# A change to a kernel

A Trainium2 kernel in raw Bass. Each change is traced through the code before it is run; then its result is given, and at the end why.

## The inputs

From the reference program:

~~~python
D_MODEL = 1024
BATCH = 1
SEQ = 256
DEPTH = 2
GRID_W = 64
CTX_LEN = 256
N_MIXERS = 2
N_ATTN_LAYERS = (DEPTH + 1) // 2
N_POOL_LAYERS = DEPTH // 2
N_MOD = 6
N_HEADS = 8
HEAD_DIM = 64
V_DIM = 2 * HEAD_DIM
ROPE_THETA = 10000.0
Q_BLOCK = 128
POOL_WINDOWS = (2, 4, 8, 16)
N_POOL_GROUPS = 4
POOL_GROUP_DIM = D_MODEL // N_POOL_GROUPS
N_EXPERTS = 32
N_EXPERT_GROUPS = 4
EXPERTS_PER_GROUP = N_EXPERTS // N_EXPERT_GROUPS
TOP_K = 2
D_EXPERT = D_MODEL // 2
MOE_BLOCK = 256
NORM_EPS = 1e-6
kernel_name = 'hybrid_diffattn_pool_moe_dit'
_drawn_inputs = setup_inputs
def setup_inputs(seed: int = 0) -> dict:
    key = jax.random.key(seed)
    ks = jax.random.split(key, 26)
    f32 = jnp.float32
    D = D_MODEL
    G = POOL_GROUP_DIM
    def nrm(k, shape, scale):
        return jax.random.normal(k, shape, f32) * scale
    return {
        'x': nrm(ks[0], (BATCH, SEQ, D), 1.0),
        'c': nrm(ks[1], (BATCH, D), 1.0),
        'ctx': nrm(ks[2], (BATCH, CTX_LEN, D), 1.0),
        'c_ctx': nrm(ks[3], (D,), 1.0),
        'ada_w': nrm(ks[4], (DEPTH, D, N_MOD * D), 0.5 * D ** -0.5),
        'ada_b': nrm(ks[5], (DEPTH, N_MOD * D), 0.01),
        'norm1_g': 1.0 + nrm(ks[6], (DEPTH, D), 0.05),
        'norm2_g': 1.0 + nrm(ks[7], (DEPTH, D), 0.05),
        'attn_w_in': nrm(ks[8], (N_ATTN_LAYERS, D, 3 * D), D ** -0.5),
        'attn_w_out': nrm(ks[9], (N_ATTN_LAYERS, N_HEADS * V_DIM, D), (N_HEADS * V_DIM) ** -0.5),
        'attn_q_gain': 1.0 + nrm(ks[10], (N_ATTN_LAYERS, HEAD_DIM), 0.05),
        'attn_k_gain': 1.0 + nrm(ks[11], (N_ATTN_LAYERS, HEAD_DIM), 0.05),
        'attn_lq1': nrm(ks[12], (N_ATTN_LAYERS, HEAD_DIM), 0.1),
        'attn_lk1': nrm(ks[13], (N_ATTN_LAYERS, HEAD_DIM), 0.1),
        'attn_lq2': nrm(ks[14], (N_ATTN_LAYERS, HEAD_DIM), 0.1),
        'attn_lk2': nrm(ks[15], (N_ATTN_LAYERS, HEAD_DIM), 0.1),
        'attn_sub_gain': 1.0 + nrm(ks[16], (N_ATTN_LAYERS, V_DIM), 0.05),
        'pool_w_in': nrm(ks[17], (N_POOL_LAYERS, D, D), D ** -0.5),
        'pool_w_group': nrm(ks[18], (N_POOL_LAYERS, N_POOL_GROUPS, G, G), G ** -0.5),
        'pool_scale': 1.0 + nrm(ks[19], (N_POOL_LAYERS, D), 0.1),
        'pool_w_out': nrm(ks[20], (N_POOL_LAYERS, D, D), D ** -0.5),
        'router_w': nrm(ks[21], (D, N_EXPERTS), D ** -0.5),
        'router_b': nrm(ks[22], (N_EXPERTS,), 0.01),
        'moe_w_gate': nrm(ks[23], (DEPTH, N_EXPERTS, D, D_EXPERT), D ** -0.5),
        'moe_w_up': nrm(ks[24], (DEPTH, N_EXPERTS, D, D_EXPERT), D ** -0.5),
        'moe_w_down': nrm(ks[25], (DEPTH, N_EXPERTS, D_EXPERT, D), D_EXPERT ** -0.5),
    }
def setup_inputs(seed=0):
    import zlib
    import numpy as np
    out = dict(_drawn_inputs(seed))
    spreads = {}
    factors = {'attn_q_gain': 5.665, 'attn_lq2': 8.0, 'router_b': 3.139}
    for name, (base, spread) in spreads.items():
        noise = np.random.default_rng([zlib.crc32(name.encode()), seed]).standard_normal(out[name].shape)
        drawn = base * np.exp(spread * noise) if base else spread * noise
        out[name] = jnp.asarray(drawn.astype(out[name].dtype))
    for name, factor in factors.items():
        out[name] = (out[name] * factor).astype(out[name].dtype)
    return out
~~~

## The kernel

This version passes the check below. Parts that the changes do not touch are left out, as marked.

~~~python
import math
from contextlib import ExitStack
import numpy as np
import concourse.bass as bass
# ... lines 5 to 10 stand in the diff
AX = mybir.AxisListType.X
P = 128
D = 1024
KC = D // P
SEQ = 256
NT = SEQ // P
HEADS, HD = 8, 64
EPS = 1e-6
LAM_INIT = 0.8 - 0.6 * math.exp(-0.3 * 0)
SCALE = HD ** -0.5
NE, NG, PER_G = 32, 4, 8
FF = 512
SLOTS = 64
OVER = (2 * SEQ) // (SLOTS + 1)
# ... lines 25 to 27 left out
HALF = SEQ
# ... lines 29 to 48 left out
LATE = (8, 11)
# ... lines 50 to 66 left out
    half = HD // 2
# ... lines 68 to 77 left out
def program(nc, x_d, ctx_d, ada_w, ada_b, w_in, w_out, pool_in, pool_grp, pool_out, router_w,
            w_gate, w_up, w_down, vec_d, row_d, const_d, rope_d, inv_n_d, out_d):
    stack = ExitStack()
    with stack:
        def sb(name, n, dt=F32):
            return stack.enter_context(nc.sbuf_tensor(name, [P, n], dt))
        def sem(name):
# ... lines 85 to 90 stand in the diff
        HT = KQH[:, 6144:10240]
        TMP = sb("TMP", 2048)
# ... lines 93 to 100 left out
        PS = stack.enter_context(nc.psum_tensor("PS", [P, 8, 512], F32))
        def bank(i, n=1):
            return PS[:, i, :] if n == 1 else PS[:, i:i + n, :].rearrange("p b n -> p (b n)")
# ... lines 104 to 107 left out
        x_sb = X[:, :].rearrange("p (t d) -> p t d", t=NT)
# ... lines 109 to 113 left out
        acc_of = {3: ring[:, work + 6144:work + 7168], 5: ring[:, work + 3072:work + 4096], 7: ring[:, work + 5120:work + 6144]}
# ... lines 115 to 132 left out
        hT = HT[:, :].rearrange("p (k t) -> p k t", k=KC)
        oT = HT[:, 2048:4096].rearrange("p (h t) -> p h t", h=HEADS)
        h2T = HT[:, 2048:4096].rearrange("p (k t) -> p k t", k=KC)
        gate_row = [TMP[:, 0:1024], TMP[:, 1024:2048], HT[:, 0:1024], HT[:, 1024:2048]]
        kT = KT[:, :].rearrange("p (h t) -> p h t", h=HEADS)
        qT = QT[:, :].rearrange("p (h t) -> p h t", h=HEADS)
        xn = KT[:, 0:2048].rearrange("p (t d) -> p t d", t=NT)
        slot = [ring[:, 12288 * i:12288 * (i + 1)] for i in range(3)]
        gu_w = [s[:, 0:8192].rearrange("p (a k f) -> p a k f", k=KC, a=2) for s in slot]
        dn_w = [s[:, 8192:12288].rearrange("p (c n) -> p c n", c=4) for s in slot]
# ... lines 143 to 148 stand in the diff
        part_lg = QT[:, 1792:2048]
        rbias2 = rope_g[:, 256:288]
        x_cols = [x_sb[:, t, :].rearrange("p (q k) -> p k q", k=KC) for t in range(NT)]
        sg = HT[:, 2048:2304].rearrange("p (t n) -> p t n", t=NT)
        t_sb = HT[:, 2560:3072]
# ... lines 154 to 160 stand in the diff
        route = sb("route", 20)
        pos, gate, pcur, dpos, dpos2 = (route[:, 4 * i:4 * i + 4] for i in range(5))
        first_slot = HT[:, 2304:2304 + NE + 8].bitcast(I32)
# ... lines 164 to 168 left out
        acc_of |= {8: QT[:, 512:1536], 11: TMP[:, 1024:2048]}
        late_w = {n: ap.rearrange("p (k n) -> p k n", k=4) for n, ap in (((8, 0), slot[1][:, 0:4096]), ((8, 1), KT),
                                                                      ((11, 0), slot[0][:, 8192:12288]), ((11, 1), slot[0][:, 8192:12288]))}
        pool_w = slot[2][:, 0:8192].rearrange("p (k n) -> p k n", k=KC)
# ... lines 173 to 179 stand in the diff
        inv_n = TMP[:, 0:1024].rearrange("p (g t) -> p g t", g=4)
        ss0, ms0 = stat[:, 0:4], stat[:, 4:8]
        ssn, msn = stat[:, 12:14], stat[:, 14:16]
# ... lines 183 to 189 left out
            return stat[:, 2 * (u % 4) + m:2 * (u % 4) + m + n]
        oss, oms = stat[:, 18:34], stat[:, 34:50]
# ... lines 192 to 197 stand in the diff
            return 0
        def bias_col(i):
            l, p = divmod(i, 6)
            c = V_ADA + 8 * (4 * l + COL_PARTS.index(p))
            return vec[:, c:c + 8]
        const_in, rows_in, vec_in, x_in, ctx_in = (sem(n) for n in ("const_in", "rows_in", "vec_in", "x_in", "ctx_in"))
        rw_in, bias0_in, bias1_in = sem("rw_in"), sem("bias0_in"), sem("bias1_in")
        late_in = [sem(f"late_in_{half}") for half in range(2)]
        unit_in = [[sem(f"unit_in_{u}_{half}") for half in range(2)] for u in range(3)]
        w_in_s = {n: sem(f"w{n}_in") for n in "vqo"}
        chain = sem("chain")
        zeroed, minus_half, silu_c, lam_sum, lam_exp = (sem(n) for n in ("zeroed", "minus_half", "silu_c", "lam_sum", "lam_exp"))
        ss_ready, ms_ready, pow_done, xn0_ready = (sem(n) for n in ("ss_ready", "ms_ready", "pow_done", "xn0_ready"))
        mod_mm, mod_raw, mod_fin, mod_used, ada_acc = (sem(n) for n in ("mod_mm", "mod_raw", "mod_fin", "mod_used", "ada_acc"))
        xt_x, xt_c, h_x, h_c = (sem(n) for n in ("xt_x", "xt_c", "h_x", "h_c"))
# ... lines 213 to 219 stand in the diff
            sem(n) for n in ("pin_in", "pout_in", "invn_in", "u_done", "up_ready", "d_ready", "y1_done", "y1_ready", "po_done"))
        diag_in, spread_in, spread_mm, spread_used = (sem(n) for n in ("diag_in", "spread_in", "spread_mm", "spread_used"))
        out_stored, borders = sem("out_stored"), sem("borders")
        class Layer:
            def __init__(self, l):
                self.l = l
                self.gu_in = [sem(f"gu_in{l}_{i}") for i in range(3)]
                self.gu2_in = [sem(f"gu2_in{l}_{i}") for i in range(3)]
                self.gu_half = sem(f"gu_half{l}")
                self.dn_in = [sem(f"dn_in{l}_{i}") for i in range(3)]
                (self.slots_known, self.picked, self.chosen, self.sg_ready, self.xg_done, self.xs_v, self.xs_a, self.xw_ready, self.gu_done,
                 self.silu_done, self.h_ready, self.tr_done, self.t_ready, self.dn_done, self.y_v, self.acc_done) = (
                    sem(f"{n}{l}") for n in ("slots_known", "picked", "chosen", "sg_ready", "xg_done", "xs_v", "xs_a", "xw_ready", "gu_done",
                                             "silu_done", "h_ready", "tr_done", "t_ready", "dn_done", "y_v", "acc_done"))
                self.ov_in, self.ov_pe, self.ov_act, self.ov_dve, self.ov_xw, self.ov_acc = (sem(f"ov_{n}{l}") for n in ("in", "pe", "act", "dve", "xw", "acc"))
# ... lines 235 to 240 left out
        def _(sp):
            def rows_of(w, c0, n):
                return w.rearrange("(k p) n -> p k n", p=P)[:, :, c0:c0 + n]
            def load_expert(L, e, s, freed=False):
                for part in range(2):
                    if freed:
                        sp.wait_ge((L.gu_half, L.gu_done)[part], e - 2)
                    for a, w in enumerate((w_gate, w_up)):
                        sp.dma_start(gu_w[s][:, a, 4 * part:4 * part + 4, :],
                                     w[L.l, e].rearrange("(p k) f -> p k f", p=P)[:, 4 * part:4 * part + 4, :]
                                     ).then_inc((L.gu_in, L.gu2_in)[part][s], 16)
# ... lines 252 to 255 left out
            sp.dma_start(x_sb, x_d[0].rearrange("(t p) d -> p t d", p=P)).then_inc(x_in, 16)
            def load_columns(i, half, u):
                sp.dma_start(unit(u)[:, :, 512 * half:512 * half + 512],
                             rows_of(ada_w[i // 6], D * (i % 6) + 512 * half, 512)).then_inc(unit_in[u][half], 16)
# ... lines 260 to 262 left out
            def load_rows(i, part, u):
                w = ada_w[i // 6, 512 * part:512 * part + 512, D * (i % 6):D * (i % 6) + D]
                sp.dma_start(unit(u)[:, 4 * part:4 * part + 4, :], w.rearrange("(k p) n -> p k n", p=P)).then_inc(unit_in[u][part], 16)
            def load_late(i, part):
                w = ada_w[i // 6, 512 * part:512 * part + 512, D * (i % 6):D * (i % 6) + D]
                sp.dma_start(late_w[i, part], w.rearrange("(k p) n -> p k n", p=P)).then_inc(late_in[part], 16)
# ... lines 269 to 309 left out
            for L in layers:
# ... lines 311 to 315 left out
                if L.l == 0:
# ... lines 317 to 322 left out
                    sp.dma_start(pout_w, rows_of(pool_out[0], 0, D)).then_inc(pout_in, 16)
# ... lines 324 to 337 left out
                if L.l == 0:
                    L1 = layers[1]
                    sp.wait_ge(L.acc_done, 4)
                    sp.dma_start(TMP[:, 0:1024], inv_n_d[0].partition_broadcast(P)).then_inc(invn_in, 16)
# ... lines 342 to 351 left out
        def _(pool):
            nc.gpsimd.memset(mhalf[:, :], -0.5).then_inc(minus_half, 1)
            pool.wait_ge(minus_half, 1)
            def inverse_root(n, ap):
                pool.wait_ge(ms_ready, n + 1)
                nc.gpsimd.tensor_tensor(ap, ap, mhalf[:, 0:ap.shape[1]], ALU.pow).then_inc(pow_done, 1)
            inverse_root(0, ms0[:, 0:2])
            inverse_root(1, ms0[:, 2:4])
            for n in range(6):
                inverse_root(2 + n, msk)
            for g in range(4):
                inverse_root(8 + g, oms[:, 4 * g:4 * g + 4])
            def windows(L):
# ... lines 365 to 367 left out
                def copy_window(slot0, b):
                    return nc.gpsimd.tensor_copy(xw[b], KQH[:, bass.ds(slot0 + xd0, 4096)].rearrange("p (k n) -> p k n", k=KC)[:, :, 0:SLOTS])
                def window(e, b):
                    return copy_window(first_of(e), b)
                pool.wait_ge(L.slots_known, 1)
                firsts = [first_of(e) for e in (1, 2)]
                pool.wait_ge(L.xs_v, 8)
                pool.wait_ge(L.xs_a, 8)
                for e, slot0 in zip((1, 2), firsts):
                    copy_window(slot0, e % 2).then_inc(L.xw_ready, 1)
                with pool.Fori(0, (NE - 3) // 2) as it:
# ... lines 379 to 385 left out
                with pool.If(n_ov > 0):
                    pool.wait_ge(L.gu_done, NE)
                    with pool.Fori(0, OVER) as i:
# ... lines 389 to 399 stand in the diff
            mm, tr = nc.tensor.matmul, nc.tensor.transpose
            def ada_mm(i, u):
                if i == 0:
                    pe.wait_ge(silu_c, 1)
                else:
                    pe.wait_ge(mod_used, TURN[i])
                for half in range(2):
                    pe.wait_ge(unit_in[u][half], 16 * UNIT_LOADS[u].index(i) + 16)
                    for c in range(2):
                        for j in range(4):
                            k = 2 * j + c
                            ins = mm(PS[32 * j:32 * j + 32, half, :], ccols[:, 32 * k:32 * k + 32],
# ... lines 412 to 433 left out
            def fin_start(i):
                pe.wait_ge(ada_acc, 14 + 2 * LATE.index(i) if i in LATE else 2 * (i - 1))
                pe.wait_ge(mod_used, TURN[i])
# ... lines 437 to 615 left out
            def norm_transpose():
                stay_busy(7, 7)
                pe.wait_ge(xn_ready, 4)
                for k in range(KC):
                    if k >= 4:
                        pe.wait_ge((h2_v, h2_a)[k % 2], (k - 4) // 2 + 1)
                    for t in range(NT):
                        ins = tr(PS[:, 4 + k % 4, P * t:P * t + P], xn[:, t, P * k:P * k + P], ident)
                    ins.then_inc(nt_tr, 1)
                pe.wait_ge(h2_v, 4)
                pe.wait_ge(h2_a, 4)
            def turn_tokens(n):
                for t in range(NT):
                    pe.wait_ge(x_upd, 4 * n + 2 * t + 2)
# ... lines 630 to 633 left out
            def route_products(L):
# ... lines 635 to 649 left out
                ada_fin(LATE[L.l])
                pe.wait_ge(rt_sel, L.l + 1)
                chosen = t2(rt(8))
                mm(PS[:, 3, 0:32], ones, chosen[:, 0, :], start=True, stop=False)
                mm(PS[:, 3, 0:32], ones, chosen[:, 1, :], start=False, stop=True).then_inc(rt_cnt, 1)
                mm(PS[:, 2, 0:32], ones, chosen[:, 1, :], start=True, stop=False)
                mm(PS[:, 2, 0:32], tri, chosen[:, 0, :], start=False, stop=True)
                mm(PS[:, 2, 32:64], tri, chosen[:, 1, :], start=True, stop=True).then_inc(rt_cnt, 1)
                stay_busy(2, 7)
            def add_zero(last):
                z = ccols[:, :].bitcast(BF16)
# ... lines 661 to 672 stand in the diff
                        ins = mm(PS[64 * f:64 * f + 64, 4, :], xs[:, k, 0:SLOTS],
                                 gu_w[s][:, :, k, 256 * f:256 * f + 256], start=k == 0, stop=k == KC - 1)
                return ins
            def transposes(s2):
                if s2 is not None:
                    for t in range(NT):
                        tr(PS[:, 5, P * t:P * t + P], s2[:, t, :], ident)
                for c in range(2):
                    ins = tr(PS[:, 5, 256 + P * c:256 + P * c + P], h_sb[:, P * c:P * c + P], ident)
                return ins
# ... lines 683 to 690 left out
            def combine(L, y, done=None):
                for f in range(2):
                    pe.wait_ge(L.y_v, y + f + 1)
                    for t in range(NT):
                        ins = mm(bank(2 * t + f), t_sb[:, P * t:P * t + P], y_sb[:, 512 * f:512 * f + 512], start=False,
# ... lines 696 to 698 left out
            def combine_overflow():
                for t in range(NT):
                    for f in range(2):
                        mm(bank(2 * t + f), t_sb[:, P * t:P * t + P], y_sb[:, 512 * f:512 * f + 512], start=False, stop=False,
# ... lines 703 to 716 stand in the diff
                gate_up(L.slot(0), dense, range(4)).then_inc(L.gu_half, 1)
                pe.wait_ge(L.gu2_in[L.slot(0)], 32)
# ... lines 719 to 732 stand in the diff
                pe.wait_ge(L.xw_ready, 1)
# ... lines 734 to 736 left out
                pe.wait_ge(L.xs_a, 8)
                pe.wait_ge(mod_used, TURN[LATE[L.l]] + 1)
                add_zero(False)
                def step(e, c, it, last=False):
                    n = c + 1
                    pe.wait_ge(L.h_ready, e + 1)
                    if c % 2 == 0:
                        pe.wait_ge(L.sg_ready, 3 * it + (c // 2 + 1))
                    transposes(None if c % 2 else sg).then_inc(L.tr_done, 1)
# ... lines 746 to 765 left out
                with pe.If(n_ov > 0):
                    with pe.Fori(0, OVER) as i:
                        with pe.If(i < n_ov):
# ... lines 769 to 772 left out
                            transposes(sg).then_inc(L.ov_pe, 1)
# ... lines 774 to 814 left out
        def _(act):
            A = nc.scalar.activation
# ... lines 817 to 840 left out
            def mod_copy(i):
# ... lines 842 to 844 left out
                for half in range(2):
                    act.wait_ge(mod_mm, 2 * n + half + 1)
                    nc.scalar.copy(modraw[:, 512 * half:512 * half + 512], bank(half)).then_inc(mod_raw, 1)
            first_copies(1)
            act.wait_ge(mod_used, 2)
            for k in range(KC):
                act.wait_ge(xt_c, k + 1)
                A(hT[:, k, 256:512], PS[:, 2 + k % 2, 0:256], ACT.Identity, bias=col(2, 1)[:, k:k + 1],
                  scale=col(2, 0)[:, k:k + 1]).then_inc(h_c, 1)
            act.wait_ge(lam_sum, 1)
            A(lam_s, lam_s, ACT.Exp).then_inc(lam_exp, 1)
            for g, p in ((0, 2), (1, 5)):
                act.dma_start(gate_row[g], ada_b[0, D * p:D * (p + 1)].partition_broadcast(P)).then_inc(bias0_in, 16)
# ... lines 858 to 865 left out
            def exponentials(u):
# ... lines 867 to 870 left out
                for m in range(2):
                    ins = A(probs[:, b, m, :], bank(score_bank(u) + m), ACT.Exp, bias=ust(b, 2 + m),
                            scale=SCALE, accum_out=ust(b, 4 + m))
                ins.then_inc(exp_done, 1)
            def outputs(g):
                act.wait_ge(o_tr, g + 1)
                A(oT[:, 4 * (g % 2):4 * (g % 2) + 4, P * (g // 2):P * (g // 2) + P],
                  bank((2, 2, 0, 1)[g]).rearrange("p (j n) -> p j n", j=4), ACT.Identity,
                  scale=vec[:, V_SUB:V_SUB + 1]).then_inc(oT_ready, 1)
            for n in range(10):
# ... lines 881 to 883 left out
                src = bank(4 + 2 * (n % 2), 2)
                if n >= 6:
                    nc.scalar.copy(vals[:, n - 6, :], src).then_inc(proj_used, 1)
                else:
# ... lines 888 to 890 left out
                    act.wait_ge(proj_used, n + 1)
# ... lines 892 to 899 stand in the diff
            exponentials(1)
            def output_copy(u):
# ... lines 902 to 906 left out
                A(o_sb[:, u % 8, :], PS[:, 3, 0:128], ACT.Identity, scale=inv_z(u, 0)).then_inc(o_ready, 1)
                if u >= 1:
                    act.wait_ge(o_ready, 2 * u)
                A(PS[:, 3, 128:256], PS[:, 3, 0:128], ACT.Square, scale=inv_z(u, 0),
                  accum_out=oss[:, u:u + 1]).then_inc(o_ready, 1)
            for u in range(16):
# ... lines 913 to 915 left out
                nc.scalar.copy(wT[:, u % 2].rearrange("p c n -> p (c n)"), bank(2)).then_inc(wT_ready, 1)
# ... lines 917 to 927 left out
            act.wait_ge(mod_used, 10)
            def square_tokens(n, t):
                act.wait_ge(x_upd, 4 * n + (t + 3 if n == 1 else 2 * t + 2))
                if n or t:
                    act.wait_ge(ssn_ready, 2 * n + t)
                A(bank(2 * t, 2), x_sb[:, t, :], ACT.Square, accum_out=ssn[:, t:t + 1]).then_inc(ssn_ready, 1)
            def norm_part():
                for t in range(NT):
                    square_tokens(1, t)
                for k in range(1, KC, 2):
                    act.wait_ge(nt_tr, k + 1)
                    A(h2T[:, k, :], PS[:, 4 + k % 4, 0:256], ACT.Identity, bias=col(1, 1)[:, k:k + 1],
# ... lines 940 to 946 stand in the diff
                    nc.scalar.copy(h2T[:, 4 * q:4 * q + 4, P * t:P * t + P], PS[:, 4 + b, :].rearrange("p (k n) -> p k n", k=4)).then_inc(xr_a, 1)
                square_tokens(n, 1)
                act.wait_ge(rt_part, L.l + 1)
# ... lines 950 to 962 stand in the diff
                    spread(L, 0, k)
# ... lines 964 to 972 stand in the diff
                        act.wait_ge(L.tr_done, e + 1)
# ... lines 974 to 977 left out
                    if not last:
                        act.wait_ge(L.gu_done, e + 2)
                        act.wait_ge(L.h_ready, e + 1)
                        A(silu_sb, PS[:, 4, 0:256], ACT.Silu).then_inc(L.silu_done, 1)
# ... lines 982 to 988 left out
                with act.If(n_ov > 0):
                    with act.Fori(0, OVER) as i:
                        with act.If(i < n_ov):
                            act.wait_ge(L.ov_pe, 2 * i + 1)
                            A(silu_sb, PS[:, 4, 0:256], ACT.Silu).then_inc(L.ov_act, 1)
                            act.wait_ge(L.ov_pe, 2 * i + 2)
                            nc.scalar.copy(t_sb, bank(5)).then_inc(L.ov_act, 1)
                    act.wait_ge(L.ov_acc, 1)
            route_part(layers[0])
# ... lines 998 to 1003 stand in the diff
                if b < 2:
# ... lines 1005 to 1008 left out
            for q in range(8):
                act.wait_ge(y1_done, q + 1)
                A(y1T[:, q, :], PS[:, 4 + q % 4, 0:256], ACT.Identity, scale=vec[:, V_PS + q:V_PS + q + 1]).then_inc(y1_ready, 1)
            route_part(layers[1])
            experts(layers[1])
            for n, q in enumerate((0, 2, 1, 3)):
                t, half = q // 2, slice(512 * (q % 2), 512 * (q % 2) + 512)
                act.wait_ge(x_upd, 12 + n + 1)
                act.dma_start(out_d[0, P * t:P * t + P, half], x_sb[:, t, half]).then_inc(out_stored, 16)
            act.wait_ge(out_stored, 64)
        @block.vector
        def _(dve):
# ... lines 1021 to 1032 left out
            def first_norm(a, src, dst):
                dve.wait_ge(ss_ready, 2 * a + 2)
                V.tensor_scalar(ms0[:, 2 * a:2 * a + 2], ss0[:, 2 * a:2 * a + 2], 1.0 / D, EPS, ALU.mult, ALU.add).then_inc(ms_ready, 1)
                dve.wait_ge(pow_done, a + 1)
# ... lines 1037 to 1059 left out
            def mod_use(i):
                l, p = divmod(i, 6)
                dve.wait_ge(mod_fin, TURN[i] + 1)
# ... lines 1063 to 1071 stand in the diff
                if i in PE_BLOCKS:
                    for m in range(who):
                        ins = V.reduce_sum(nt_tmp[:, 8 * m:8 * m + 8], parts[:, :, :, m], AX)
                    link(ins)
                q = COL_PARTS.index(p)
# ... lines 1077 to 1089 left out
                ins.then_inc(mod_used, 1)
            def accumulate_late(i, part, weights):
                n = 2 * LATE.index(i) + part
                dve.wait_ge(late_in[part], 16 * LATE.index(i) + 16)
                for k in range(4):
                    c = weights[:, 4 * part + k:4 * part + k + 1]
                    if part == 0 and k == 0:
# ... lines 1097 to 1104 stand in the diff
                acc = acc_of.get(i, modraw)
                if i == 3:
# ... lines 1107 to 1109 left out
                elif i >= 3:
                    dve.wait_ge(mod_fin, i if acc_of.get(i - 1, modraw) is acc else i - 1)
                for k in range(KC):
                    if k % 4 == 0:
                        dve.wait_ge(unit_in[u][k // 4], 16 * UNIT_LOADS[u].index(i) + 16)
# ... lines 1115 to 1124 left out
            def first_use(half):
# ... lines 1126 to 1139 left out
                ins.then_inc(mod_used, 1)
                dve.wait_ge(mod_used, half + 1)
# ... lines 1142 to 1228 left out
            def squares(g):
                dve.wait_ge(o_ready, 8 * (g + 1))
                V.tensor_scalar(oms[:, 4 * g:4 * g + 4], oss[:, 4 * g:4 * g + 4], OUT_SCALE ** -2 / P, EPS * OUT_SCALE ** -2,
                                ALU.mult, ALU.add).then_inc(ms_ready, 1)
            def normalise(g):
                dve.wait_ge(pow_done, 8 + g + 1)
# ... lines 1235 to 1258 left out
            def add_experts(L):
                for n, q in enumerate((0, 2, 1, 3)):
                    dve.wait_ge(L.acc_done, n + 1)
                    xs = x_sb[:, q // 2, 512 * (q % 2):512 * (q % 2) + 512]
                    V.tensor_tensor(xs, xs, bank(q), ALU.add).then_inc(x_upd, 1)
            def residual(g, first, wait):
                for q in range(4):
                    wait(q)
                    if g or q:
                        dve.wait_ge(x_upd, 4 * g + q)
                    half = slice(512 * (q % 2), 512 * (q % 2) + 512)
# ... lines 1270 to 1281 stand in the diff
                    V.tensor_scalar(h2T[:, k, :], PS[:, 4 + k % 4, 0:256], col(1, 0)[:, k:k + 1],
                                    col(1, 1)[:, k:k + 1], ALU.mult, ALU.add).then_inc(h2_v, 1)
            def norm_sums(L):
# ... lines 1285 to 1292 stand in the diff
                return const[:, c:c + n].unsqueeze(1).broadcast_to([P, m, n])
            def routing(L):
# ... lines 1295 to 1300 left out
                cnt = rt(6)[:, 0:32]
# ... lines 1302 to 1308 stand in the diff
                link(ins)
                link(V.reduce_max(mx, pr, AX))
                V.tensor_tensor(pr, pr, across(mx), ALU.subtract).then_inc(lg_ready, 1)
# ... lines 1312 to 1364 left out
            def positions(L):
                pd, late, tile_e, cnt = t2(rt(9)), rt(12, 64)[:, 32:64], rt(7, 8), rt(6)[:, 0:32]
# ... lines 1367 to 1372 left out
                V.tensor_copy(first_slot[:, 0:NE], dstart).then_inc(L.slots_known, 1)
# ... lines 1374 to 1388 left out
            def overflow_tiles(L):
# ... lines 1390 to 1394 left out
                def tiles(c):
# ... lines 1396 to 1400 left out
            def overflow_slots(L):
# ... lines 1402 to 1409 left out
                link(V.scalar_tensor_tensor(tile_s[:, 0:OVER], const[:, C_IOTA:C_IOTA + OVER], float(SLOTS), tile_s[:, 0:OVER], ALU.mult, ALU.add))
                link(V.tensor_scalar(tile_s[:, 0:OVER], tile_s[:, 0:OVER], float(SLOTS), 2.0 * SEQ, ALU.add, ALU.min))
# ... lines 1412 to 1415 left out
            def choose(n, g, done, count, ready):
                for a in range(2):
                    for t in range(NT):
                        i = 2 * a + t
                        ins = V.tensor_scalar(part[a][:, t, 0:n], const[:, C_IOTA:C_IOTA + n], pcur[:, i:i + 1],
                                              gate[:, i:i + 1], ALU.is_equal, ALU.mult)
                ins.then_inc(done, 1)
# ... lines 1423 to 1431 stand in the diff
                return V.tensor_tensor(y_sb[64 * second:64 * second + 64, 512 * f:512 * f + 512], PS[64 * f:64 * f + 64, 6, :],
# ... lines 1433 to 1438 stand in the diff
                dve.wait_ge(L.xg_done, KC)
                pick(L, dpos2)
                positions(L)
                choose(PAIR, sg, L.chosen, 1, L.sg_ready)
                overflow_tiles(L)
                def hidden(n):
                    dve.wait_ge(L.silu_done, n)
                    V.tensor_tensor(h_pairs, silu_sb.rearrange("p (q b) -> p q b", b=2),
# ... lines 1447 to 1456 stand in the diff
                        V.tensor_scalar(pcur, pcur, -float(PAIR), None, ALU.add).then_inc(L.chosen, 1)
                        g = 3 * it + c // 2
                        dve.wait_ge(L.chosen, 2 * g + 2)
                        dve.wait_ge(L.tr_done, e + 1)
                        choose(PAIR, sg, L.chosen, 2 * g + 3, L.sg_ready)
# ... lines 1462 to 1474 left out
                with dve.If(n_ov > 0):
                    with dve.Fori(0, OVER) as i:
                        with dve.If(i < n_ov):
                            V.tensor_scalar(pcur, pcur, -float(SLOTS), None, ALU.add).then_inc(L.ov_dve, 1)
# ... lines 1479 to 1487 left out
            residual(0, 4, lambda q: dve.wait_ge(op_done, q + 1))
# ... lines 1489 to 1539 left out
~~~

## The check

Each version is built for the chip and then run in the instruction-level simulator with its race detector on. The run must end, and the outputs must be finite and agree with the reference within bounds. A version can fail by a data race, a semaphore race, a deadlock, NaN or inf, wrong values, a read of memory that it has not written, or a refusal by the build. The simulator fills memory that was never written with NaN and refuses most reads of bytes that still belong to an earlier tile.

## Change 1, to the kernel above

~~~diff
--- before.py
+++ after.py
@@ -5,6 +5,7 @@
 from concourse import mybir
 F32 = mybir.dt.float32
 BF16 = mybir.dt.bfloat16
+F32R = mybir.dt.float32r
 I32 = mybir.dt.int32
 ALU = mybir.AluOpType
 ACT = mybir.ActivationFunctionType
@@ -85,6 +86,10 @@
             return stack.enter_context(nc.semaphore(name))
         ring = sb("ring", 36864)
         X = sb("X", 2048)
+        with nc.sbuf_tensor("HI", [P, 2048], F32R) as HI, nc.sbuf_tensor("AFTER_HI", [P, 4096], F32), \
+                nc.sbuf_tensor("LO", [P, 2048], F32R) as LO, nc.sbuf_tensor("AFTER_LO", [P, 1536], F32), \
+                nc.sbuf_tensor("PICK", [P, 512], F32R) as PICK:
+            pass
         KQH = sb("KQH", 10240)
         KT = KQH[:, 0:4096]
         QT = KQH[:, 4096:6144]
@@ -143,6 +148,8 @@
         dn_rows = [s[:, 8192:12288].rearrange("p (a b n) -> p a b n", a=2, b=2) for s in slot]
         xd0 = 2048
         dense = KQH[:, xd0:xd0 + 4096].rearrange("p (k n) -> p k n", k=KC)
+        xhi = HI[:, :].rearrange("p (t d) -> p t d", t=NT)
+        xlo = LO[:, :].rearrange("p (t d) -> p t d", t=NT)
         xw = [KT[:, 512 * b:512 * b + 512].rearrange("p (k n) -> p k n", k=KC) for b in range(2)]
         res_t = QT[:, 0:512]
         rw = rope_g[:, 0:256].rearrange("p (k e) -> p k e", k=KC)
@@ -154,7 +161,7 @@
         silu_sb = HT[:, 3072:3328]
         h_sb = HT[:, 3328:3584]
         h_pairs = h_sb.rearrange("p (b q) -> p q b", b=2)
-        picked = HT[:, 3584:4096].rearrange("p (t n) -> p t n", t=NT)
+        picked = PICK[:, :].rearrange("p (t n) -> p t n", t=NT)
         part = [rope_g[:, 256 * a:256 * a + 256].rearrange("p (t n) -> p t n", t=NT) for a in range(2)]
         part_d = rope_g[:, :].rearrange("p (t n) -> p t n", t=NT)
         y_sb = TMP[:, 0:1024]
@@ -173,7 +180,7 @@
         grp_w = slot[2][:, 8192:10240].rearrange("p (g i n) -> p g i n", g=4, i=2)
         pout_w = slot[0][:, 0:8192].rearrange("p (k n) -> p k n", k=KC)
         dT = KT[:, 2048:4096].rearrange("p (b t) -> p b t", b=8)
-        y1T = KT[:, 0:2048].rearrange("p (b t) -> p b t", b=8)
+        y1T = HT[:, 2048:4096].rearrange("p (b t) -> p b t", b=8)
         up = QT[:, 0:2 * UP].rearrange("p (i t) -> p i t", i=2)
         pool_sum = [TMP[:, 1024:1024 + 2 * UP].rearrange("p (i t) -> p i t", i=2),
                     QT[:, 2 * UP:4 * UP].rearrange("p (i t) -> p i t", i=2)]
@@ -192,6 +199,9 @@
         def col(l, what):
             c = 32 * l + 8 * what
             return cols[:, c:c + 8]
+        def gather_bank(half, k):
+            b = (6, 7, 3, 2)[k % 4] if half else 4 + k % 4
+            return PS[:, b, 0:HALF]
         def score_bank(u):
             return 4 + 2 * (u % 2) if u < 7 else (6, 0, 4)[u % 3]
         def fin_bank(i):
@@ -213,7 +223,7 @@
         proj_done, proj_used, sq_ready, qn_ready, kq_tr, kq_in = (sem(n) for n in ("proj_done", "proj_used", "sq_ready", "qn_ready", "kq_tr", "kq_in"))
         scored, max_ready, exp_done, w_ready, w_tr, wT_ready, pv_done, o_ready, on_ready, o_tr, oT_ready = (
             sem(n) for n in ("scored", "max_ready", "exp_done", "w_ready", "w_tr", "wT_ready", "pv_done", "o_ready", "on_ready", "o_tr", "oT_ready"))
-        op_done, x_upd, ssn_ready, xn_ready, nt_tr, h2_v, h2_a = (sem(n) for n in ("op_done", "x_upd", "ssn_ready", "xn_ready", "nt_tr", "h2_v", "h2_a"))
+        op_done, x_upd, ssn_ready, xn_ready, nt_tr, h2_v, h2_a, lo_ready = (sem(n) for n in ("op_done", "x_upd", "ssn_ready", "xn_ready", "nt_tr", "h2_v", "h2_a", "lo_ready"))
         xr_tr, xr_v, xr_a, rb_mm, rw_ready = (sem(n) for n in ("xr_tr", "xr_v", "xr_a", "rb_mm", "rw_ready"))
         rt_part, rt_sb, rt_logit, lg_ready, lg_exp, rt_sel, rt_cnt, routed = (sem(n) for n in ("rt_part", "rt_sb", "rt_logit", "lg_ready", "lg_exp", "rt_sel", "rt_cnt", "routed"))
         pin_in, pout_in, invn_in, u_done, up_ready, d_ready, y1_done, y1_ready, po_done = (
@@ -389,11 +399,13 @@
                         with pool.If(i < n_ov):
                             pool.wait_ge(L.dn_done, NE + i)
                             window(i + NE, 0).then_inc(L.ov_xw, 1)
-            inverse_root(12, msn)
+            for t in range(NT):
+                inverse_root(12 + t, msn[:, t:t + 1])
             windows(layers[0])
             for t in range(NT):
-                inverse_root(13 + t, msn[:, t:t + 1])
-            inverse_root(15, msn)
+                inverse_root(14 + t, msn[:, t:t + 1])
+            for t in range(NT):
+                inverse_root(16 + t, msn[:, t:t + 1])
             windows(layers[1])
         @block.tensor
         def _(pe):
@@ -661,12 +673,12 @@
                 for b in range(4):
                     ins = mm(bank(b), z[:, 0:128], z[:, :], start=not last, stop=last, skip_group_check=True)
                 return ins
-            def gather(half, k, tiles=range(NT)):
-                b = 4 + k % 4 if half == 0 else (7, 3)[k % 2]
-                for t in tiles:
-                    ins = mm(PS[:, b, 0:HALF], xn[:, t, P * k:P * k + P], picked[:, t, :],
-                             start=t == 0, stop=t == NT - 1)
-                return ins
+            def gather_high(half, k, t):
+                part = xhi[:, t, :].rearrange("p (q k) -> p k q", k=KC)[:, k, :]
+                mm(gather_bank(half, k), part, picked[:, t, :], start=t == 0, stop=False)
+            def gather_low(half, k, t):
+                part = xlo[:, t, :].rearrange("p (q k) -> p k q", k=KC)[:, k, :]
+                return mm(gather_bank(half, k), part, picked[:, t, :], start=False, stop=t == NT - 1)
             def gate_up(s, xs, ks):
                 for k in ks:
                     for f in range(2):
@@ -703,14 +715,22 @@
                            skip_group_check=True)
             def experts(L):
                 pe.wait_ge(L.picked, 1)
+                pe.wait_ge(lo_ready, 2 * L.l + 1)
+                for k in range(4):
+                    gather_high(0, k, 0)
+                    gather_low(0, k, 0)
+                pe.wait_ge(L.picked, 2)
                 pe.wait_ge(xn_ready, 4 * L.l + 2)
                 for k in range(4):
-                    gather(0, k, (0,))
-                pe.wait_ge(L.picked, 2)
+                    gather_high(0, k, 1)
+                pe.wait_ge(lo_ready, 2 * L.l + 2)
                 for k in range(KC):
                     if k >= 4:
                         pe.wait_ge((L.xs_v, L.xs_a)[k % 2], (k - 4) // 2 + 1)
-                    gather(0, k, range(NT) if k >= 4 else (1,)).then_inc(L.xg_done, 1)
+                        gather_high(0, k, 0)
+                        gather_low(0, k, 0)
+                        gather_high(0, k, 1)
+                    gather_low(0, k, 1).then_inc(L.xg_done, 1)
                 pe.wait_ge(L.gu_in[L.slot(0)], 32)
                 pe.wait_ge(L.xs_v, 4)
                 pe.wait_ge(L.xs_a, 4)
@@ -719,14 +739,19 @@
                 gate_up(L.slot(0), dense, range(4, KC)).then_inc(L.gu_done, 1)
                 pe.wait_ge(L.picked, 4)
                 for k in range(KC):
-                    if k >= 2:
-                        pe.wait_ge((L.xs_v, L.xs_a)[k % 2], 4 + k // 2)
-                    gather(1, k).then_inc(L.xg_done, 1)
-                    if k == 2:
-                        pe.wait_ge(L.h_ready, 1)
-                        pe.wait_ge(L.sg_ready, 1)
-                        transposes(sg).then_inc(L.tr_done, 1)
+                    if k == 3:
+                        pe.wait_ge(L.slots_known, 1)
+                    if k >= 4:
+                        pe.wait_ge((L.xs_v, L.xs_a)[k % 2], 4 + (k - 4) // 2 + 1)
+                    for t in range(NT):
+                        gather_high(1, k, t)
+                        ins = gather_low(1, k, t)
+                    ins.then_inc(L.xg_done, 1)
+                pe.wait_ge(L.h_ready, 1)
+                pe.wait_ge(L.sg_ready, 1)
+                transposes(sg).then_inc(L.tr_done, 1)
                 pe.wait_ge(L.t_ready, 1)
+                pe.wait_ge(L.xs_v, 7)
                 pe.wait_ge(L.dn_in[L.slot(0)], 16)
                 down(L.slot(0)).then_inc(L.dn_done, 1)
                 pe.wait_ge(L.gu_in[L.slot(1)], 32)
@@ -892,8 +917,9 @@
                     nc.scalar.square(sq, raw).then_inc(sq_ready, 1)
                 if 2 <= n <= 7:
                     kq_copy(n - 2)
-            for g, p in ((2, 2), (3, 5)):
-                act.dma_start(gate_row[g], ada_b[1, D * p:D * (p + 1)].partition_broadcast(P)).then_inc(bias1_in, 16)
+            def load_bias(g, p):
+                act.dma_start(gate_row[g][0:1, :], ada_b[1, D * p:D * (p + 1)].partition_broadcast(1)).then_inc(bias1_in, 16)
+            load_bias(2, 2)
             def load_router():
                 act.dma_start(rw, router_w.rearrange("(p k) e -> p k e", p=P)).then_inc(rw_in, 16)
             load_router()
@@ -940,7 +966,11 @@
                       scale=col(1, 0)[:, k:k + 1]).then_inc(h2_a, 1)
             def route_part(L):
                 n = 2 * L.l
+                def high_parts(t):
+                    act.wait_ge(pow_done, 13 + 4 * L.l + t)
+                    A(xhi[:, t, :], x_sb[:, t, :], ACT.Identity, scale=msn[:, t:t + 1]).then_inc(xn_ready, 1)
                 square_tokens(n, 0)
+                high_parts(0)
                 for b in range(3):
                     t, q = divmod(b, 2)
                     act.wait_ge(xr_tr, 4 * L.l + b + 1)
@@ -950,13 +980,10 @@
                 nc.scalar.copy(part_lg, PS[:, 0, 0:256]).then_inc(rt_sb, 1)
                 act.wait_ge(lg_ready, L.l + 1)
                 A(rt(0), rt(0), ACT.Exp).then_inc(lg_exp, 1)
-                act.wait_ge(pow_done, 13 + 3 * L.l)
-                for t in range(NT):
-                    A(xn[:, t, :].rearrange("p (k q) -> p k q", k=KC), x_cols[t], ACT.Identity, scale=msn[:, t:t + 1]).then_inc(xn_ready, 1)
+                high_parts(1)
             def spread(L, half, k):
-                b = 4 + k % 4 if half == 0 else (7, 3)[k % 2]
-                act.wait_ge(L.xg_done, 8 * half + k + 1)
-                A(dense[:, k, HALF * half:HALF * half + HALF], PS[:, b, 0:HALF], ACT.Identity,
+                act.wait_ge(L.xg_done, KC * half + k + 1)
+                A(dense[:, k, HALF * half:HALF * half + HALF], gather_bank(half, k), ACT.Identity,
                   bias=col(L.l, 3)[:, k:k + 1], scale=col(L.l, 2)[:, k:k + 1]).then_inc(L.xs_a, 1)
             def experts(L):
                 for k in range(1, KC, 2):
@@ -964,9 +991,10 @@
                 act.wait_ge(L.gu_done, 1)
                 A(silu_sb, PS[:, 4, 0:256], ACT.Silu).then_inc(L.silu_done, 1)
                 spread(L, 1, 1)
+                spread(L, 1, 3)
                 act.wait_ge(L.tr_done, 1)
                 nc.scalar.copy(t_sb, PS[:, 5, :]).then_inc(L.t_ready, 1)
-                for k in range(3, KC, 2):
+                for k in range(5, KC, 2):
                     spread(L, 1, k)
                 def step(e, c, last=False, first=False):
                     if not first:
@@ -998,6 +1026,7 @@
             experts(layers[0])
             act.wait_ge(layers[0].acc_done, 4)
             load_router()
+            load_bias(3, 5)
             norm_part()
             for b in range(8):
                 act.wait_ge(u_done, b + 1)
@@ -1063,9 +1092,12 @@
                 if i:
                     dve.wait_ge(mod_used, TURN[i])
                 if p not in COL_PARTS:
-                    dve.wait_ge((bias0_in, bias1_in)[l], 32)
                     g = gate_row[2 * l + (p == 5)]
-                    V.tensor_tensor(g, bank(fin_bank(i), 2), g, ALU.add).then_inc(mod_used, 1)
+                    if l:
+                        V.tensor_copy(g, bank(fin_bank(i), 2)).then_inc(mod_used, 1)
+                    else:
+                        dve.wait_ge(bias0_in, 32)
+                        V.tensor_tensor(g, bank(fin_bank(i), 2), g, ALU.add).then_inc(mod_used, 1)
                     return
                 parts = bank(0, 2).rearrange("p (k j m) -> p k j m", k=KC, j=4)
                 who = 2 if i < 2 else 1
@@ -1097,8 +1129,12 @@
                         ins = V.tensor_scalar(acc_of[i], late_w[i, part][:, k, :], c, None, ALU.mult)
                     else:
                         ins = V.scalar_tensor_tensor(acc_of[i], late_w[i, part][:, k, :], c, acc_of[i], ALU.mult, ALU.add)
-                    if k < 3:
+                    if k < 3 or part:
                         link(ins)
+                if part:
+                    late = LATE.index(i)
+                    dve.wait_ge(bias1_in, 16 * late + 16)
+                    ins = V.tensor_tensor(acc_of[i][0:1, :], acc_of[i][0:1, :], gate_row[2 + late][0:1, :], ALU.add)
                 ins.then_inc(ada_acc, 1)
                 dve.wait_ge(ada_acc, 13 + n)
             def accumulate(i, u):
@@ -1270,12 +1306,21 @@
                     link(V.tensor_tensor(res_t, bank(first + q), gate_row[g][:, half], ALU.mult))
                     xs = x_sb[:, q // 2, half]
                     V.tensor_tensor(xs, xs, res_t, ALU.add).then_inc(x_upd, 1)
+                    if q == 1:
+                        mean_square(g, 0)
+            def mean_square(n, t):
+                dve.wait_ge(ssn_ready, 2 * n + t + 1)
+                V.tensor_scalar(msn[:, t:t + 1], ssn[:, t:t + 1], 1.0 / D, EPS, ALU.mult, ALU.add).then_inc(ms_ready, 1)
+            def low_parts(L, t):
+                dve.wait_ge(xn_ready, 4 * L.l + t + 1)
+                V.scalar_tensor_tensor(xlo[:, t, :], x_sb[:, t, :], msn[:, t:t + 1], xhi[:, t, :],
+                                       ALU.mult, ALU.subtract).then_inc(lo_ready, 1)
             def norm_part():
                 for t in range(NT):
                     dve.wait_ge(ssn_ready, 2 + t + 1)
                     dve.wait_ge(x_upd, 4 + t + 3)
                     V.tensor_scalar(msn[:, t:t + 1], ssn[:, t:t + 1], 1.0 / D, EPS, ALU.mult, ALU.add).then_inc(ms_ready, 1)
-                    dve.wait_ge(pow_done, 14 + t)
+                    dve.wait_ge(pow_done, 15 + t)
                     V.tensor_scalar(xn[:, t, :], x_sb[:, t, :], msn[:, t:t + 1], None, ALU.mult).then_inc(xn_ready, 1)
                 for k in range(0, KC, 2):
                     dve.wait_ge(nt_tr, k + 1)
@@ -1285,8 +1330,8 @@
                 n = 2 * L.l
                 dve.wait_ge(xr_tr, 4 * L.l + 4)
                 V.tensor_copy(h2T[:, 4:8, P:2 * P], PS[:, 7, :].rearrange("p (k n) -> p k n", k=4)).then_inc(xr_v, 1)
-                dve.wait_ge(ssn_ready, 2 * n + 2)
-                V.tensor_scalar(msn, ssn, 1.0 / D, EPS, ALU.mult, ALU.add).then_inc(ms_ready, 1)
+                mean_square(n, 1)
+                low_parts(L, 0)
             def across(ap, n=NE):
                 return ap.unsqueeze(2).broadcast_to([P, NT, n])
             def row(c, n, m=NT):
@@ -1302,7 +1347,7 @@
                 dcum, dsel_all, dsel = rt(15, 32), rt(13, 128), (t2(rt(13)), t2(rt(14)))
                 dve.wait_ge(rt_logit, L.l + 1)
                 lg = PS[:, 1, 0:64].rearrange("p (t e) -> p t e", t=NT)
-                dve.wait_ge(pow_done, 13 + 3 * L.l)
+                dve.wait_ge(pow_done, 14 + 4 * L.l)
                 dve.wait_ge(rw_ready, L.l + 1)
                 for tt in range(NT):
                     ins = V.scalar_tensor_tensor(pr[:, tt], lg[:, tt], msn[:, tt:tt + 1], rbias2, ALU.mult, ALU.add)
@@ -1423,9 +1468,8 @@
                 dve.wait_ge(done, count)
                 V.tensor_tensor(g, part[0][:, :, 0:n], part[1][:, :, 0:n], ALU.add).then_inc(ready, 1)
             def spread_v(L, half, k):
-                b = 4 + k % 4 if half == 0 else (7, 3)[k % 2]
-                dve.wait_ge(L.xg_done, 8 * half + k + 1)
-                V.tensor_scalar(dense[:, k, HALF * half:HALF * half + HALF], PS[:, b, 0:HALF],
+                dve.wait_ge(L.xg_done, KC * half + k + 1)
+                V.tensor_scalar(dense[:, k, HALF * half:HALF * half + HALF], gather_bank(half, k),
                                 col(L.l, 2)[:, k:k + 1], col(L.l, 3)[:, k:k + 1], ALU.mult, ALU.add).then_inc(L.xs_v, 1)
             def gated_outputs(L, second, f):
                 g = gate_row[2 * L.l + 1]
@@ -1433,6 +1477,7 @@
                                        g[64 * f:64 * f + 64, 512 * f:512 * f + 512], ALU.mult)
             def experts(L):
                 pick(L, dpos)
+                low_parts(L, 1)
                 link(V.tensor_scalar(dpos2, dpos, -float(HALF), None, ALU.add))
                 for k in range(0, KC, 2):
                     spread_v(L, 0, k)
@@ -1447,10 +1492,10 @@
                                     PS[:, 4, 256:512].rearrange("p (q b) -> p q b", b=2), ALU.mult).then_inc(L.h_ready, 1)
                 spread_v(L, 1, 0)
                 hidden(1)
-                spread_v(L, 1, 2)
+                for k in range(2, KC, 2):
+                    spread_v(L, 1, k)
                 overflow_slots(L)
-                spread_v(L, 1, 4)
-                spread_v(L, 1, 6)
+                dve.wait_ge(L.xg_done, 2 * KC)
                 mod_use(LATE[L.l])
                 def step(e, c, it, last=False):
                     if c % 2 == 0 and not isinstance(it, int):
~~~

### Trace

1. The hunks, in order.
 - F32R is added. HI, LO and PICK are allocated and released before KQH.
 - `xhi` and `xlo` are new views. `picked` becomes F32R, and `y1T` moves to HT[2048:4096].
 - `gather_bank` uses banks 4-7 for half 0 and 6, 7, 3, 2 for half 1. `lo_ready` is added.
 - Pool roots are split per token. PE gathers become high/low pairs with new waits.
 - ACT: `load_bias` writes one partition, with its second load later; `high_parts` and the spread order change.
 - DVE: bias row, `mean_square`, `low_parts`, pow counts, spread order and a wait on `xg_done`.

2. Where do the views lie? In columns, HI is 0-2047, AFTER_HI 2048-6143, LO 6144-8191, AFTER_LO 8192-9727 and PICK 9728-10239. The total is 10240, exactly KQH's size, so releasing them before KQH adds no space. HI is KT[0:2048], where `xn` lies. LO is HT[0:2048], which is `gate_row[2]` and `gate_row[3]`. PICK is the old HT[3584:4096].

3. Are the operands legal? Both matmul sides are F32R. `xhi` is written by an ACT activation and `xlo` by DVE `scalar_tensor_tensor`, each through its F32R view. `picked` is written in `pick`, whose body is left out, under the same name. Outputs are 256 fp32 columns, half a bank. The stationary view steps 8 elements and gives feature q*8+k, the order that `x_cols` gave. `xlo` is x*msn - xhi, so the two products restore the precision.

4. Root counts: Pool gives 2, 8 and 12, then 13, 14 (layer 0), 15, 16 (`norm_part`), 17, 18 (layer 1). `13 + 4 * L.l + t` gives 13, 14, 17, 18; `15 + t` gives 15, 16; routing's `14 + 4 * L.l` gives 14, 18. Squares count 1, 2, then 3, 4, then 5, 6. `mean_square(2, 0)` asks for 5. `xn_ready` is 1, 2, then 3, 4, then 5, 6, and `4 * L.l + t + 1` matches. All agree.

5. Can `mean_square(g, 0)` inside `residual` hang? DVE has made x_upd 4g+2 by then, which is what `square_tokens(n, 0)` waits for; in layer 0 ACT writes banks 0-1 while the residual reads from bank 4. ACT first waits `act.wait_ge(mod_used, 10)`. The calls that reach 10 are in omitted lines; ten of the twelve parts are not LATE. No printed line puts one after the residual.

6. Is LO safe against the gate rows in layer 0? `load_bias(2, 2)` puts its row in HT[0:1024], and `accumulate_late(8, 1)` reads it after bias1_in 16. `low_parts` for token 0 overwrites it from `norm_sums`. The accumulate call is omitted. It also reads KT as late weights, which `high_parts(0)` may now overwrite before lg_ready. The old xn write was held until lg_ready, so this is the largest unprinted dependence. No printed line shows the accumulate after it.

7. Later gate rows: `mod_use(8)` writes HT[0:1024] after `dve.wait_ge(L.xg_done, 2 * KC)`, when all LO reads are complete. `load_bias(3, 5)` follows acc_done 4 and lands in LO's token 1 half, free by then. In layer 1 `low_parts(L, 0)` follows `residual(2)` on DVE. The second follows `pick`, which depends on rt_sel and counts; PE issues `ada_fin(11)`, behind ada_acc 16, before those counts. The bias row is therefore consumed first. The bias sits on one partition of the accumulator that the ones product sums, so it enters once, and `tensor_copy` need not add it. The second bias increment cannot satisfy the wait for 16, being issued only after layer 0's acc_done.

8. `y1T` against `h2T`: norm_part's h2T is consumed before ACT, which has waited for all u_done, writes y1T. The later h2T copies wait on xr_tr. PE matmuls complete in program order (Trainium skill, "TensorE: Matmul & The Clock Gate"), so a turn transpose issued after the output products covers their reads. oT and h2T already share this region in layer 0. The move frees KT[0:2048] for the early xhi.

9. Half 0 by hand. For k=0..3 token 0 starts banks 4-7, after picked 1 and lo_ready 2l+1; lo_ready itself follows xn_ready, so xhi is covered. Token 1 high waits picked 2 and xn_ready, low waits lo_ready 2l+2. k=4 waits xs_v 1 and k=7 waits xs_a 2, then refill banks 4 and 7. Each bank holds one group at a time, so a start does not clear another open group's bits, which the Trainium skill's "PSUM — Partial Sum Buffer" warns of. DVE calls `low_parts(L, 1)` before its first spread, and ACT's `high_parts(1)` itself waits for pow 14 or 18, behind ACT's wait for lg_ready, which DVE raises in `routing`, before that call: no cycle.

10. Half 1: k=0..3 use 6, 7, 3, 2; k=4 waits xs_v 5, k=5 xs_a 5, k=6 xs_v 6, k=7 xs_a 6. ACT spreads 1 and 3 before waiting tr_done, so k=7 is served. DVE does 0, hidden, 2, 4, 6. PE's transposes come after k=7 and need h_ready 1 and sg_ready 1, which DVE gives earlier. Bank 2 held counts; slots_known at k=3 follows `positions`, and `cnt` is in SBUF. `down` writes bank 6 after xs_v 7, which is half 1's k=4 spread.

11. Is bank 3's last read, by DVE at k=6, complete before `add_zero` writes banks 0-3? The printed direct waits are xs_a 8 and the one on mod_used, which DVE raises in `mod_use(LATE[L.l])` after its spreads. Besides, `pe.wait_ge(L.xw_ready, 1)` comes earlier, and Pool increments it after `pool.wait_ge(L.xs_v, 8)` and xs_a 8. That closes it. The same waits protect xhi in KT from the window copies.

12. Does `mod_use` collide with the new banks? Its old place already coexisted with live banks 3 to 7 and counts in 2, leaving the pair 0-1, which half 1 does not use.

13. Weighing: the riskiest new access is ACT's early write of xhi over KT, next to the late weights. Its deciding call is unprinted, and pow 13 orders it only behind the first half of the residual. For printed accesses, bank 3 is closed by xw_ready and LO by xg_done 16. No fault was traced, so a pass is forecast, with a data race as the main remaining risk.

Verdict before the run: it passes the check (chance of passing: 77 in 100).

### Result

The version read memory that it had not written, or went out of bounds.

~~~text
RuntimeError: Attempt to read data for sbuf tensor KQH (id: 13) accessed memory that's potentially conflicting with
  - LO (line 90, 
~~~

## Trying a fix

The message, cut after "line 90,", says that a read through KQH met bytes last written through LO. `copy_window` reads 64 columns in each of eight 512-column blocks from `slot0 + xd0`. The last block starts at 5632 + slot0. With slot0 above 448, as late experts reach, it passes dense's end at 6144 into HT[0:64], up to 6207 at slot0 512. Before the change those columns were always written through KQH. Now `low_parts` writes them through LO; `mod_use(8)` rewrites them in layer 0, but in layer 1 `mod_use(11)` rewrites only HT[1024:2048]. A repair can write HT[0:64] through KQH after the last LO gather and before Pool's windows. Just before DVE's last spread fits: its xs_v 8 releases Pool. No other printed read shows this slip.

~~~diff
--- before.py
+++ after.py
@@ -1494,4 +1494,7 @@
                 hidden(1)
                 for k in range(2, KC, 2):
+                    if k == KC - 2:
+                        dve.wait_ge(L.xg_done, 2 * KC)
+                        link(V.memset(HT[:, 0:SLOTS], 0.0))
                     spread_v(L, 1, k)
                 overflow_slots(L)
~~~

xg_done 16 ends every LO read, and the linked memset precedes xs_v 8, so Pool finds bytes owned by KQH. PE's k=7 gather needs xs_a 6 and its k=6 gather xs_v 6, both earlier, so the added wait closes no cycle. Layer 0's `mod_use(8)` still overwrites the row later, and layer 1's `residual(2)` has already read it. The unprinted place of `accumulate_late(8, 1)` remains the main risk, with a second hidden fault behind it; a pass is likelier. Chance of passing: 80 in 100.

The patched version passed the check.

The pass confirms that the 64 columns were the refused ones; not run on a chip. The memset quiets the ownership check, as zero weights already dropped those values. Which experts start above 448, and that `link` waits, rest on left-out lines. "its xs_v 8 releases Pool" omits `xs_a` 8. DVE's last spread now waits for PE's last gather. Untested alternative: Pool's own memset in layer 1 after its `xs_a` 8 wait.

## Why change 1 failed

The rule comes from the message: in most reads, bytes that still belong to one tensor may not be read under another's name, even where the values read cannot matter. Before the change the overrun was protected by its owner, since `gate_row[2]` is a view of KQH. Columns past slot 511 hold no token, their `xlo` bytes are finite, and `choose` gives them zero weight, so by the code only the checker objects. A chip was not run.

The trace in hindsight. Step 11 said of the window copies "The same waits protect xhi in KT from the window copies". That holds, but it looks only at where they write and when, never at how far their source reaches. Step 2 had placed LO at 6144, directly behind `dense`, so both ends of the sum were at hand.

Step 7 holds: at `xg_done` 16 the PE has finished with LO, and `mod_use(8)` may write there. Step 13 went further and was wrong when it called LO closed "by xg_done 16" for all printed accesses: that count ends the PE reads but does not change the owner, and the printed `copy_window` can still read LO's first 64 columns.

Step 12's accumulator pair, banks 0-1, holds, as `fin_bank` returns 0: between `ada_fin(LATE[L.l])` and `mod_use`, the PE writes its counts to banks 2 and 3, its half 0 gathers to banks 4-7, expert 0's `gate_up` to bank 4 and its half 1 gathers to banks 6, 7, 3 and 2. Step 6's worry about `xhi` over late weights in KT was left open; the patched version keeps that order and passed.

To carry over. When the same bytes carry two tensors' names and lie beside a buffer read with a runtime start, add the buffer's base, the largest start, the last block's offset and the width. Then check under which name every overrun byte was last written, in each layer.
